# A change to a kernel

A Trainium2 kernel in raw Bass. Each change is traced through the code before it is run; then its result is given, and at the end why.

## The inputs

From the reference program:

~~~python
D_MODEL = 1024
BATCH = 1
SEQ = 512
DEPTH = 2
GRID_W = 64
CTX_LEN = 256
N_MIXERS = 2
N_ATTN_LAYERS = (DEPTH + 1) // 2
N_GLA_LAYERS = DEPTH // 2
ALPHA = (2.0 * DEPTH) ** 0.25
BETA = (8.0 * DEPTH) ** -0.25
LN_EPS = 1e-5
DIFF_HEADS = 8
DIFF_HEAD_DIM = D_MODEL // DIFF_HEADS // 2
Q_BLOCK = 128
ROPE_BASE = 10000.0
ROT_FREQS = DIFF_HEAD_DIM // 4
GLA_HEADS = 4
GLA_DK = D_MODEL // 2 // GLA_HEADS
GLA_DV = D_MODEL // GLA_HEADS
GLA_GATE_RANK = 16
GLA_TAU = 16.0
GLA_CHUNK = 64
N_EXPERTS = 16
N_GROUPS = 4
EXPERTS_PER_GROUP = N_EXPERTS // N_GROUPS
TOP_K = 2
D_EXPERT = D_MODEL // 2
MOE_BLOCK = 128
kernel_name = 'hybrid_diffattn_gla_grouped_moe_prefix'
_drawn_inputs = setup_inputs
def setup_inputs(seed: int = 0) -> dict:
    key = jax.random.key(seed)
    ks = jax.random.split(key, 24)
    def nrm(k, shape, scale):
        return jax.random.normal(k, shape, jnp.float32) * scale
    dk_tot = GLA_HEADS * GLA_DK
    dv_tot = GLA_HEADS * GLA_DV
    return {
        'x': nrm(ks[0], (BATCH, SEQ, D_MODEL), 1.0),
        'c': nrm(ks[1], (BATCH, D_MODEL), 1.0),
        'ctx': nrm(ks[2], (BATCH, CTX_LEN, D_MODEL), 1.0),
        'c_ctx': nrm(ks[3], (D_MODEL,), 1.0),
        'ada_w': nrm(ks[4], (DEPTH, D_MODEL, 6 * D_MODEL), D_MODEL ** -0.5),
        'ada_b': nrm(ks[5], (DEPTH, 6 * D_MODEL), 0.02),
        'ln_g': 1.0 + nrm(ks[6], (DEPTH, 2, D_MODEL), 0.02),
        'ln_b': nrm(ks[7], (DEPTH, 2, D_MODEL), 0.02),
        'attn_w_qkv': nrm(ks[8], (N_ATTN_LAYERS, D_MODEL, 3 * D_MODEL), D_MODEL ** -0.5),
        'attn_w_o': nrm(ks[9], (N_ATTN_LAYERS, D_MODEL, D_MODEL), BETA * D_MODEL ** -0.5),
        'attn_lambda': nrm(ks[10], (N_ATTN_LAYERS, 4, DIFF_HEAD_DIM), 0.1),
        'attn_subln_g': 1.0 + nrm(ks[11], (N_ATTN_LAYERS, 2 * DIFF_HEAD_DIM), 0.02),
        'gla_w_in': nrm(ks[12], (N_GLA_LAYERS, D_MODEL, 2 * dk_tot + 2 * dv_tot), D_MODEL ** -0.5),
        'gla_wg_down': nrm(ks[13], (N_GLA_LAYERS, 2, D_MODEL, GLA_GATE_RANK), D_MODEL ** -0.5),
        'gla_wg_up': nrm(ks[14], (N_GLA_LAYERS, 2, GLA_GATE_RANK, dk_tot), GLA_GATE_RANK ** -0.5),
        'gla_bg': nrm(ks[15], (N_GLA_LAYERS, 2, dk_tot), 0.1),
        'gla_norm_g': 1.0 + nrm(ks[16], (N_GLA_LAYERS, GLA_DV), 0.02),
        'gla_w_o': nrm(ks[17], (N_GLA_LAYERS, dv_tot, D_MODEL), BETA * dv_tot ** -0.5),
        'router_w': nrm(ks[18], (D_MODEL, N_EXPERTS), D_MODEL ** -0.5),
        'router_b': nrm(ks[19], (N_EXPERTS,), 0.01),
        'moe_w_gate': nrm(ks[20], (DEPTH, N_EXPERTS, D_MODEL, D_EXPERT), D_MODEL ** -0.5),
        'moe_w_up': nrm(ks[21], (DEPTH, N_EXPERTS, D_MODEL, D_EXPERT), D_MODEL ** -0.5),
        'moe_w_down': nrm(ks[22], (DEPTH, N_EXPERTS, D_EXPERT, D_MODEL), BETA * D_EXPERT ** -0.5),
    }
def setup_inputs(seed=0):
    import zlib
    import numpy as np
    out = dict(_drawn_inputs(seed))
    spreads = {}
    factors = {'attn_subln_g': 4.037, 'gla_bg': 2.956, 'gla_norm_g': 5.367}
    for name, (base, spread) in spreads.items():
        noise = np.random.default_rng([zlib.crc32(name.encode()), seed]).standard_normal(out[name].shape)
        drawn = base * np.exp(spread * noise) if base else spread * noise
        out[name] = jnp.asarray(drawn.astype(out[name].dtype))
    for name, factor in factors.items():
        out[name] = (out[name] * factor).astype(out[name].dtype)
    return out
~~~

## The kernel

This version passes the check below. Parts that the changes do not touch are left out, as marked.

~~~python
from contextlib import ExitStack
import math
import numpy as np
import concourse.bass as bass
from concourse import mybir
ALU = mybir.AluOpType
ACT = mybir.ActivationFunctionType
F32 = mybir.dt.float32
I32 = mybir.dt.int32
AX = mybir.AxisListType
P = 128
D = 1024
KC = D // P
SEQ, CTX = 512, 256
TOK = SEQ + CTX
LT, CT = SEQ // P, CTX // P
# ... lines 17 to 20 left out
GRID_W, ROT = 64, HD // 4
GH, DK, DV = 4, 128, 256
RANK = 16
TAU = 16.0
NE, NG, EPG = 16, 4, 4
FE = D // 2
LAMBDA0 = 0.8 - 0.6 * math.exp(0.0)
SLOT = 4096
RING = 6
MAXB = [(TOK * 2 + NE * (P - 1)) // P, (SEQ * 2 + NE * (P - 1)) // P]
NBMAX = TOK // P
# ... lines 32 to 40 stand in the diff
GLA0 = len(STREAM)
STREAM += [("gla", 1, j) for j in range(6)]
STREAM += [("gap", 1, 0), ("gap", 1, 1)]
STREAM += [("wo", 1, 0), ("wo", 1, 1)]
MOE1 = len(STREAM)
# ... lines 46 to 54 stand in the diff
    "turn_ev": 12,
    "turn_use": 12,
    "y_mm": 6,
    "z_done": 6,
    "bn": 6,
    "ln_sqrt": 6,
    "ln_n": 6,
    "hf_rdy": 6,
    "aff": 1,
    "y_all": 1,
    "scat": 192,
# ... lines 66 to 82 left out
def after(l, name, v):
    return v + (LAYER0_COUNTS[name] if l else 0)
def constants():
# ... lines 86 to 105 left out
    for lv in range(7):
        masks.append((((i[:, None] ^ i[None, :]) >> lv) == 1).astype(np.float32))
# ... lines 108 to 116 left out
def build(nc, a, out, consts, dumps=None):
    dumps = dumps or {}
    stack = ExitStack()
    with stack:
# ... lines 121 to 124 left out
        def dram(name, shape, dt=F32):
            return nc.dram_tensor(name, shape, dt, kind="Internal").ap()
        ring = sb("ring", RING * SLOT)
# ... lines 128 to 138 left out
        hfd = [dram(f"ffn_in{l}", [TILES[l] * P, D]) for l in range(2)]
# ... lines 140 to 152 left out
        bst, mv, sd = take(12), take(2), take(2)
        W2 = take(12)
        bgc = take(8)
        epst = take(1)
        rb = take(16)
        bstot, etot = take(24), take(12)
        ctot = [8, 22]
        routed = [idx32[:, 0:12], idx32[:, 12:24]]
        destI, addrI = routed
        tidI = idx32[:, 24:30]
        idxcur = idx32[:, 30:31]
        zeroI = idx32[:, 31:32]
        slotI = idx32[:, 32:60]
        inclI = idx32[:, 60:76]
        peI = idx32[:, 76:160]
# ... lines 168 to 174 stand in the diff
        const_ld, x_ld, silu_c = sem("const_loaded"), sem("x_loaded"), sem("silu_c_done")
        ada_row = sem("ada_row_ready")
        adab_ld = [sem(f"ada_bias_loaded{i}") for i in range(2)]
        ada_st = [sem(f"ada_row_stored{i}") for i in range(2)]
        modc_ld = [sem(f"mod_cols_loaded{l}") for l in range(2)]
        xt_mm = [sem(f"x_transposed{l}") for l in range(2)]
        ht_l = [sem(f"h_latent_ready{l}") for l in range(2)]
        ht_c = [sem(f"h_context_ready{l}") for l in range(2)]
        S = {}
        for n in ("proj_mm", "qraw", "rot_mm", "rope_cos", "rope_done", "ctx_ev", "v_mm", "v_ev",
                  "sc_mm", "sc_half", "maxed", "exped", "pmix", "at_mm", "at_ev_lo", "at_ev_hi", "o_mm", "o_ev",
# ... lines 186 to 189 left out
                  "tl_exp", "tl_done", "kc_exp", "kc_done", "kc_mm", "kc_ev", "st_mm", "st_ev", "off_mm", "off_ev", "go_mm", "go_ev",
                  "gss", "wz", "pool_ld", "passed", "bg_ld", "xsave_st", "mask_ld", "init", "outst"):
            S[n] = sem(n)
        L = [{n: sem(n) for n in LAYER0_COUNTS}]
        L.append(dict(L[0]))
        for l in range(2):
            L[l].update({n: sem(f"{n}{l}") for n in (
                "tbl", "tok_zero", "idx", "gath",
                "xt", "xt_a", "xt_v", "g_mm", "u_mm", "silu", "gmul", "gt_mm", "gt_ev", "yd_mm", "y_a", "y_v", "y_st", "yfill")})
# ... lines 199 to 232 left out
        QK = A3[:, 0:4096].rearrange("p (h k t) -> p h k t", h=GH, k=2)
# ... lines 234 to 236 left out
        W0, W1 = slot(GLA0 + 6), slot(GLA0 + 7)
        GB = [W[:, 0:2 * TOK].rearrange("p (d t) -> p d t", d=2) for W in (W0, W1)]
        LS = W0[:, 1536:3072].rearrange("p (d t) -> p d t", d=2)
        LVB = [x.rearrange("p (k t) -> p k t", k=2) for x in (W0[:, 3072:4096], W1[:, 1536:2560], W1[:, 2560:3584])]
# ... lines 241 to 253 left out
        def src_of(p):
            kind, l, j = STREAM[p]
            if kind == "ada":
                return a["ada_w"][l].rearrange("(p c) n -> p c n", c=KC)[:, :, j * 512:(j + 1) * 512]
            if kind == "qkv":
                return a["attn_w_qkv"][0].rearrange("(p c) n -> p c n", c=KC)[:, :, j * 512:(j + 1) * 512]
            if kind == "gla":
                return a["gla_w_in"][0].rearrange("(p c) n -> p c n", c=KC)[:, :, j * 512:(j + 1) * 512]
            w = a["attn_w_o"][0] if l == 0 else a["gla_w_o"][0]
            return w.rearrange("(p c) n -> p c n", c=KC)[:, :, j * 512:(j + 1) * 512]
        def used_value(p):
            return PLAIN.index(p) + 1
        vr_tiles = [(j, t) for j, tiles in ((2, NT), (3, NT), (4, LT), (5, LT)) for t in range(tiles)]
        VR_CUT = [len(vr_tiles) * k // 8 for k in range(9)]
# ... lines 268 to 279 stand in the diff
            sp.dma_start(c_raw[:, 0:8], a["c"][0].rearrange("(p c) -> p c", c=KC)).then_inc(const_ld, 16)
            sp.dma_start(c_raw[:, 8:16], a["c_ctx"].rearrange("(p c) -> p c", c=KC)).then_inc(const_ld, 16)
            def load_bias(n):
                _, l, j = STREAM[ADA_ITEMS[n]]
                if n >= 2:
                    sp.wait_ge(ada_row, n - 1)
                sp.dma_start(adab[n % 2], a["ada_b"][l][j * 512:(j + 1) * 512].unsqueeze(0).to_broadcast([2, 512])
                             ).then_inc(adab_ld[n % 2], 16)
            def store_row(n):
# ... lines 289 to 311 stand in the diff
                uw = a["moe_w_up"][l].rearrange("e (p c) n -> p e (c n)", c=KC)
# ... lines 313 to 321 stand in the diff
                issue(p)
                if p == 1:
                    for t in range(NT):
                        src = a["x"][0][t * P:(t + 1) * P, :] if t < LT else a["ctx"][0][(t - LT) * P:(t - LT + 1) * P, :]
                        sp.dma_start(xst[:, t, :], src).then_inc(x_ld, 16)
                    sp.dma_start(cs[:, :], consts[:, 4 * P + 64:4 * P + 64 + 2 * SEQ]).then_inc(S["cs_ld"], 16)
            for l in range(2):
                for p in range(RING if l == 0 else GLA0, MOEBASE[l]):
                    if STREAM[p][0] != "gap":
                        issue(p)
                    if p == ADA_ITEMS[4] + RING - 1:
                        sp.wait_ge(S["o_ev"], 48)
                        load_bias(4)
                        load_bias(5)
                    if p == GLA0:
                        sp.wait_ge(S["rope_done"], 16)
# ... lines 338 to 353 stand in the diff
                    for par in range(2):
                        v = sp.value_load(inclI[0:1, bass.ds(2 * m - 2 + par, 1)], min_val=1, max_val=64)
                        sp.wait_ge(L[l]["yd_mm"], v)
                        issue_expert(l, 2 + par, 2 * m + par)
# ... lines 358 to 364 stand in the diff
                ring_wait(p)
                if n == 0:
                    pe.wait_ge(silu_c, 1)
                else:
                    pe.wait_ge(ada_row, n)
                cw = c_act.rearrange("p (s c) -> p c s", s=2)
                for c in range(KC):
                    mm = pe.matmul(bank[7][0:2, :], cw[:, c, :], w[:, c, :], start=(c == 0), stop=(c == KC - 1))
                mm.then_inc(ring_used, 1)
            def transpose_x(l):
# ... lines 375 to 385 left out
            for n in range(4):
                ada(n)
# ... lines 388 to 392 left out
            for hg in range(2):
                base = 4 + 3 * hg
# ... lines 395 to 401 left out
                for part in range(2):
                    p = base + part
                    ring_wait(p)
                    w = slot(p).rearrange("p (c n) -> p c n", c=KC)
# ... lines 406 to 420 left out
                    pe.sem_inc(ring_used, 1)
                rotate(8 * hg + 7)
                p = base + 2
                ring_wait(p)
                w = slot(p).rearrange("p (c n) -> p c n", c=KC)
# ... lines 426 to 434 left out
                pe.sem_inc(ring_used, 1)
# ... lines 436 to 459 left out
                def turn_probs(k):
# ... lines 461 to 469 left out
                    else:
                        pe.sem_inc(S["at_mm"], 1)
# ... lines 472 to 493 left out
            def mixer_out(l):
                q = turns(l)
                n = TILES[l]
                w0 = [p for p, it in enumerate(STREAM) if it[0] == "wo" and it[1] == l]
                wv = [slot(p).rearrange("p (c n) -> p c n", c=KC) for p in w0]
                src = [oall, R1][l]
                def turn(k):
                    kind, t = q[k]
                    if k >= 1:
                        pe.wait_ge(L[l]["turn_ev"], after(l, "turn_ev", k))
                    if kind == "o":
                        pe.wait_ge(L[l]["on_rdy"], after(l, "on_rdy", t + 1))
                        s = src[:, t, :]
# ... lines 507 to 513 left out
                def use(k):
                    kind, t = q[k]
                    pe.wait_ge(L[l]["turn_ev"], after(l, "turn_ev", k + 1))
                    if kind == "o":
                        if t == 0:
                            ring_wait(w0[0])
                            ring_wait(w0[1])
                        if t >= 2:
                            pe.wait_ge(L[l]["z_done"], after(l, "z_done", t - 1))
                        for h in range(2):
                            for c in range(KC):
                                mm = pe.matmul(bank[4 * (t % 2) + h][:, :], oT[k % 2][:, c, :], wv[h][:, c, :],
                                               start=(c == 0), stop=(c == KC - 1))
# ... lines 527 to 534 stand in the diff
                        for c in range(KC):
                            mm = pe.matmul(bank[6][:, t * 16:(t + 1) * 16], oT[k % 2][:, c, :], rwt[:, c, :],
                                           start=(c == 0), stop=(c == KC - 1), skip_group_check=True)
                        mm.then_inc(L[l]["turn_use"], 1)
                turn(0)
                for k in range(len(q)):
# ... lines 541 to 546 stand in the diff
                tot = RT[:, 96 + n * 16:112 + n * 16]
                pe.wait_ge(L[l]["mask"], after(l, "mask", 1))
                pe.matmul(bank[6][:, 0:n * 16], tri, Mv, start=True, stop=False, skip_group_check=True)
                pe.matmul(bank[6][:, 0:n * 16], ones, PM, start=False, stop=True, skip_group_check=True)
                pe.matmul(bank[5][:, 0:16], ones, tot, start=True, stop=True).then_inc(L[l]["rank_mm"], 1)
            def moe(l):
                E = L[l]
                base = MOEBASE[l]
                def turn(j, first=False):
                    pe.wait_ge(E["gath"], 16 * (j + 1))
                    if not first:
                        pe.wait_ge(E["xt_a"], j)
                        pe.wait_ge(E["xt_v"], j)
                    for c in range(KC):
                        mm = pe.transpose(bank[c // 4][:, (c % 4) * P:(c % 4 + 1) * P],
                                          xrow.rearrange("p (q c) -> p c q", c=KC)[:, c, :], ident)
                    mm.then_inc(E["xt"], 1)
                pe.wait_ge(E["tbl"], 1)
# ... lines 565 to 571 stand in the diff
                    with pe.If(j + 1 < nb):
                        par = pe.value_load(peI[0:1, bass.ds(3 * j, 1)], min_val=0, max_val=1)
# ... lines 574 to 582 stand in the diff
                        w = weights(0, FE)
                        for c in range(KC):
                            mm = pe.matmul(bank[3][:, :], xT[:, c, :], w(c, 0, FE), start=(c == 0), stop=(c == KC - 1))
                        mm.then_inc(E["u_mm"], 1)
                        w = weights(1, FE)
                        for h in range(2):
                            for c in range(KC):
                                mm = pe.matmul(gbank[h], xT[:, c, :], w(c, h * 256, 256), start=(c == 0), stop=(c == KC - 1))
                            mm.then_inc(E["g_mm"], 1)
                        def turn_gate(h):
                            pe.wait_ge(E["gmul"], 2 * j + h + 1)
# ... lines 594 to 596 left out
                        turn_gate(0)
                        turn(j + 1)
                        turn_gate(1)
                        w = weights(2, D)
                        pe.wait_ge(E["y_a"], j + 1)
                        pe.wait_ge(E["y_v"], j + 1)
                        for h in range(2):
                            pe.wait_ge(E["gt_ev"], 2 * j + h + 1)
                            for o in range(2):
                                for c in (2 * h, 2 * h + 1):
                                    mm = pe.matmul(bank[5 + o][:, :], gT[:, c, :], w(c, o * 512, 512), start=(c == 0), stop=(c == 3),
# ... lines 608 to 620 stand in the diff
            transpose_x(1)
            pe.wait_ge(ht_l[1], KC)
            pe.wait_ge(ht_c[1], KC)
            for i in range(8):
                part, h = divmod(i, 4)
                p = GLA0 + part
                if h == 0:
                    ring_wait(p)
                w = slot(p).rearrange("p (c n) -> p c n", c=KC)
                if i >= 2:
                    pe.wait_ge(S["gq_ev"], i - 1)
# ... lines 632 to 641 left out
                if h == 3:
# ... lines 643 to 645 left out
                    pe.sem_inc(ring_used, 1)
# ... lines 647 to 656 left out
            def project(n):
                j, t = vr_tiles[n]
                p = GLA0 + j
                if t == 0:
                    ring_wait(p)
                w = slot(p).rearrange("p (c n) -> p c n", c=KC)
# ... lines 663 to 667 left out
                if n + 1 == len(vr_tiles) or vr_tiles[n + 1][0] != j:
                    pe.wait_ge(S["gv_mm"], n + 1)
                    pe.sem_inc(ring_used, 1)
# ... lines 671 to 679 left out
            def level(h, k):
# ... lines 681 to 685 left out
                src = QK[:, h] if k == 0 else LVB[(7 * h + k - 1) % 3]
                for b in range(4):
                    mm = pe.matmul(bank[4 + lv % 2][:, b * P:(b + 1) * P], src[:, 1, b * P:(b + 1) * P],
                                   src[:, 0, b * P:(b + 1) * P], start=True, stop=True, skip_group_check=True)
# ... lines 690 to 725 left out
            def outputs(h, t):
# ... lines 727 to 733 left out
                for s in range(LT):
                    lhs = SD[h % 2][:, t, :] if s == t else SO[:, OFF.index((s, t)), :]
# ... lines 736 to 739 left out
                pe.matmul(b[:, 0:DV], qb, ST[:, 1, :], start=False, stop=True).then_inc(S["go_mm"], 1)
            gates(0)
            for h in range(GH):
                for k in range(8):
# ... lines 744 to 749 left out
                    elif k < 4:
                        outputs(h - 1, k)
                    elif k == 4:
                        off_diagonal(h, 0)
                        off_diagonal(h, 1)
                    elif k == 5:
                        off_diagonal(h, 2)
                        context_keys(h)
                    elif k == 6:
# ... lines 759 to 769 left out
            moe(1)
        @block.scalar
        def _(act):
# ... lines 773 to 779 left out
            def context_h(l):
                act.wait_ge(modc_ld[l], 16 * 4)
                mvv = modc[l].rearrange("p (v s c) -> p v s c", v=2, s=2)
                for c in range(KC):
                    act.wait_ge(xt_mm[l], c + 1)
                    act.activation(hT[:, c, SEQ:TOK], bank[3 + c % 3][:, 0:CTX], ACT.Identity,
                                   bias=mvv[:, 0, 1, c:c + 1], scale=mvv[:, 1, 1, c:c + 1]).then_inc(ht_c[l], 1)
# ... lines 787 to 789 left out
            for hg in range(2):
# ... lines 791 to 805 left out
                def probs(k):
# ... lines 807 to 815 left out
                    if t < LT:
                        for m in range(2):
                            act.activation(PR[k % 2][:, m, 0:SEQ], (b0, b1)[m][:, :], ACT.Exp, bias=st[:, 4 + m:5 + m],
                                           scale=scale, accum_out=st[:, 6 + 2 * m:7 + 2 * m])
                    for m in range(2):
                        src = b2[:, m * CTX:(m + 1) * CTX] if t < LT else (b0, b1)[m][:, 0:CTX]
                        ins = act.activation(PR[k % 2][:, m, SEQ:TOK], src, ACT.Exp,
                                             bias=st[:, 4 + m:5 + m], scale=scale, accum_out=st[:, 7 + 2 * m:8 + 2 * m])
# ... lines 824 to 851 left out
                probs(0)
                for k in range(len(units)):
                    out(k)
                    if k:
                        square(k - 1)
                    if k + 1 < len(units):
                        probs(k + 1)
                    fin(k)
                square(len(units) - 1)
            act.wait_ge(S["act"], cnt[0])
# ... lines 862 to 879 stand in the diff
            def moe(l):
                E = L[l]
                act.wait_ge(E["tbl"], 1)
                nb = act.value_load(inclI[0:1, NE - 1:NE], min_val=2, max_val=MAXB[l] + 1)
                def turned(j):
                    act.wait_ge(E["xt"], j + 1)
                    act.activation(xT[:, 4:8, :], bank[1][:, :].rearrange("p (c t) -> p c t", c=4), ACT.Copy).then_inc(E["xt_a"], 1)
                act.sem_inc(E["y_a"], 1)
                act.dma_start(ypad[l][(MAXB[l] + 1) * P:, :], X[l][:, 0, :]).then_inc(E["y_st"], 16)
                turned(0)
                with act.Fori(0, MAXB[l]) as j:
                    with act.If(j + 1 < nb):
# ... lines 892 to 895 left out
                        act.wait_ge(E["yd_mm"], j + 2)
# ... lines 897 to 901 left out
                stores = act.value_load(countI[0:1, 0:1], min_val=16, max_val=16 * 28)
                act.wait_ge(E["y_st"], stores)
                act.sem_inc(E["y_all"], 1)
                for t in range(TILES[l]):
                    act.wait_ge(E["bn2"], after(l, "bn2", t + 1))
                    act.activation(sd[:, 1:2], mv[:, 1:2], ACT.Sqrt, bias=epst).then_inc(E["ln2_sqrt"], 1)
            mixer_out(0)
            moe(0)
# ... lines 910 to 929 left out
            def log_sigmoid(h, part):
                if part == 0:
                    if h:
                        act.wait_ge(S["ls_done"], 3 * h)
                    for d in range(2):
                        act.wait_ge(S["gu_mm"], 2 * h + d + 1)
                        bg = bgc[:, 4 * d + h:4 * d + h + 1]
                        act.activation(LS[:, d, 0:SEQ], bank[2 * d][:, :], ACT.Abs, bias=bg)
                        link(act.activation(LS[:, d, SEQ:TOK], bank[2 * d + 1][:, 0:CTX], ACT.Abs, bias=bg))
                else:
                    link(act.activation(LS[:, :, :], LS[:, :, :], ACT.Exp, scale=-1.0))
                    act.activation(LS[:, :, :], LS[:, :, :], ACT.Ln, bias=1.0).then_inc(S["ls_exp"], 1)
# ... lines 942 to 945 left out
            bias = lambda n: bstot[:, n:n + 1]
            def decay_context(h):
# ... lines 948 to 951 left out
                act.activation(KXG[:, 0, :], bf[:, SEQ:TOK], ACT.Exp, scale=-inv, bias=bias(ctot[h % 2]))
                act.activation(KXG[:, 1, :], bb[:, SEQ:TOK], ACT.Exp, scale=-inv, bias=bias(ctot[h % 2] + 1)).then_inc(S["kc_exp"], 1)
            def decay_blocks(h):
# ... lines 955 to 957 left out
                if h >= 2:
                    act.wait_ge(S["go_mm"], 4 * (h - 1))
                act.activation(tl[:, 0, :], bf[:, 0:SEQ], ACT.Exp, scale=inv)
                act.activation(tl[:, 2, :], bb[:, 0:SEQ], ACT.Exp, scale=inv)
                for b in range(4):
                    act.activation(tl[:, 1, b * P:(b + 1) * P], bf[:, b * P:(b + 1) * P], ACT.Exp, scale=-inv, bias=bias(b))
                    act.activation(tl[:, 3, b * P:(b + 1) * P], bb[:, b * P:(b + 1) * P], ACT.Exp, scale=-inv, bias=bias(4 + b))
# ... lines 965 to 967 left out
            def off_diagonal(h, g):
                act.wait_ge(S["off_mm"], 3 * h + g + 1)
                if g == 0 and h:
                    act.wait_ge(S["go_mm"], 4 * h)
# ... lines 972 to 1026 left out
            act.activation(rstd[:, 0:16], ss[:, 0:16], ACT.Sqrt, bias=epst, scale=1.0 / DV).then_inc(S["rms_sqrt"], 1)
            mixer_out(1)
            moe(1)
        @block.vector
        def _(v):
# ... lines 1032 to 1036 left out
            def ada(n):
                j = STREAM[ADA_ITEMS[n]][2]
                v.wait_ge(ring_used, used_value(ADA_ITEMS[n]))
                if n == 4:
                    v.wait_ge(S["o_mm"], 48)
                v.wait_ge(adab_ld[n % 2], 16 * (n // 2 + 1))
                if n >= 2:
                    v.wait_ge(ada_st[n % 2], 16 * (n // 2))
                one = 1.0 if j in (2, 3, 8, 9) else 0.0
                v.scalar_tensor_tensor(adat[n % 2], bank[7][0:2, :], one, adab[n % 2], ALU.add, ALU.add).then_inc(ada_row, 1)
# ... lines 1047 to 1053 left out
            v.memset(epst, EPS).then_inc(S["init"], 1)
            for n in range(4):
                ada(n)
# ... lines 1057 to 1068 left out
            for hg in range(2):
# ... lines 1070 to 1112 left out
                def turned(k):
# ... lines 1114 to 1120 left out
                    else:
                        v.sem_inc(S["at_ev_lo"], 1)
# ... lines 1123 to 1131 left out
            def rms_rows(l):
                nh, w = (HEADS, P) if l == 0 else (GH, DV)
                n = TILES[l]
                src = [oall, R1][l]
                v.wait_ge(S["rms_sqrt"], l + 1)
                link(v.reciprocal(rstd[:, 0:n * nh], rstd[:, 0:n * nh]))
                if l == 0:
                    link(v.tensor_scalar(rstd, rstd, 1.0 - LAMBDA0, None, ALU.mult))
                for t in range(n):
                    o = src[:, t, :].rearrange("p (h w) -> p h w", h=nh)
                    r = rstd[:, t * nh:(t + 1) * nh].unsqueeze(2).to_broadcast([P, nh, w])
                    link(v.tensor_tensor(o, o, r, ALU.mult))
                    g = normg[l].unsqueeze(1).to_broadcast([P, nh, w])
                    if t == 0:
                        v.wait_ge(L[l]["rows_ld"], after(l, "rows_ld", 16))
                    v.tensor_tensor(o, o, g, ALU.mult).then_inc(L[l]["on_rdy"], 1)
            def stats(l, t, x, name_bn, name_sqrt, name_n, col):
                link(v.bn_stats(bst[:, 0:6], x[:, 0:512]))
                link(v.bn_stats(bst[:, 6:12], x[:, 512:1024]))
                v.bn_aggr(mv, bst.rearrange("p (k s) -> p k s", k=2)).then_inc(L[l][name_bn], 1)
                v.wait_ge(L[l][name_bn], after(l, name_bn, t + 1))
                v.wait_ge(L[l][name_sqrt], after(l, name_sqrt, t + 1))
                link(v.reciprocal(sd[:, col:col + 1], sd[:, col:col + 1]))
                v.tensor_scalar(x, x, mv[:, 0:1], sd[:, col:col + 1], ALU.subtract, ALU.mult).then_inc(L[l][name_n], 1)
                v.wait_ge(L[l][name_n], after(l, name_n, t + 1))
            def mixer_norm(l):
                for t in range(TILES[l]):
                    v.wait_ge(L[l]["y_mm"], after(l, "y_mm", t + 1))
                    if t == 0:
                        v.wait_ge(S["xres_ld"], 16 * (NT + (LT if l else 0)))
                    v.wait_ge(L[l]["rows2_ld"], after(l, "rows2_ld", 48 if t < LT else 64))
                    for h in range(2):
                        ins = v.tensor_tensor(Z[:, h * 512:(h + 1) * 512], bank[4 * (t % 2) + h][:, :], gm[:, h * 512:(h + 1) * 512], ALU.mult)
                    ins.then_inc(L[l]["z_done"], 1)
                    v.wait_ge(L[l]["z_done"], after(l, "z_done", t + 1))
# ... lines 1167 to 1172 stand in the diff
                m = n * 16
                Mv, PM, aff = RT[:, 0:m], RT[:, 96:112 + m], RT[:, 208:208 + m]
                sel, rk, tmp = RT[:, 304:304 + m], RT[:, 400:400 + m], RT[:, 496:496 + m]
                gs, gk, gt = RT[:, 592:592 + 4 * n], RT[:, 616:616 + 4 * n], RT[:, 640:640 + 4 * n]
                AB = RT[:, 664:664 + 2 * m]
                t2 = RT[:, 856:856 + 2 * m]
                big = RT[:, 1048:1496]
                f1, f2, f3, f4 = (RT[:, 1496 + 12 * i:1496 + 12 * i + 2 * n] for i in range(4))
                nbk, incl, excl = RT[:, 1560:1576], RT[:, 1576:1592], RT[:, 1592:1608]
                E28, P28, pet = RT[:, 1608:1636], RT[:, 1636:1664], RT[:, 1664:1748]
                def rank4(s, r, t, groups):
# ... lines 1184 to 1218 left out
            def route_2(l):
                n = TILES[l]
# ... lines 1221 to 1269 left out
                v.tensor_copy(inclI, incl).then_inc(E["tbl"], 1)
            def moe(l):
                E = L[l]
                v.wait_ge(E["tbl"], 1)
                nb = v.value_load(inclI[0:1, NE - 1:NE], min_val=2, max_val=MAXB[l] + 1)
# ... lines 1275 to 1277 left out
                v.sem_inc(E["y_v"], 1)
                turned(0)
                with v.Fori(0, MAXB[l]) as j:
                    with v.If(j + 1 < nb):
# ... lines 1282 to 1290 left out
                        v.wait_ge(E["yd_mm"], j + 2)
                        v.wait_ge(E["y_st"], 16 * (j + 1))
                        v.tensor_copy(ysb[:, 512:1024], bank[6][:, :]).then_inc(E["y_v"], 1)
                n = TILES[l]
                for t in range(n):
                    x = X[l][:, t, :]
                    ya, yb = yab[l][2 * (t % 2)], yab[l][2 * (t % 2) + 1]
                    v.wait_ge(E[f"ya_ld{t % 2}"], after(l, f"ya_ld{t % 2}", 32 * (t // 2 + 1)))
                    if t == 0:
                        v.wait_ge(E["rows3_ld"], after(l, "rows3_ld", 48))
                    if t == LT:
                        v.wait_ge(E["rows3_ld"], after(l, "rows3_ld", 64))
                    link(v.tensor_scalar(ya, ya, W2[:, t:t + 1], None, ALU.mult))
                    link(v.scalar_tensor_tensor(ya, yb, W2[:, n + t:n + t + 1], ya, ALU.mult, ALU.add))
                    v.tensor_tensor(ya, ya, gm, ALU.mult).then_inc(E["z2_done"], 1)
# ... lines 1306 to 1321 stand in the diff
            v.wait_ge(ht_l[1], KC)
            v.wait_ge(S["mask_ld"], 16)
            def log_sigmoid(h, d):
                gb = GB[h % 2]
                v.wait_ge(S["ls_exp"], h + 1)
                bg = bgc[:, 4 * d + h:4 * d + h + 1]
                v.tensor_scalar(gb[:, d, 0:SEQ], bank[2 * d][:, :], bg, 0.0, ALU.add, ALU.min)
                link(v.tensor_scalar(gb[:, d, SEQ:TOK], bank[2 * d + 1][:, 0:CTX], bg, 0.0, ALU.add, ALU.min))
                link(v.tensor_tensor(LS[:, d, :], gb[:, d, :], LS[:, d, :], ALU.subtract))
                for o, w in [(b * P, P) for b in range(4)] + [(SEQ, CTX)]:
                    src, dst = LS[:, d, o:o + w], gb[:, d, o:o + w]
                    if d:
                        src, dst = src[:, ::-1], dst[:, ::-1]
                    one = ones[:, 0:1].to_broadcast([P, w])
                    ins = v.tensor_tensor_scan(dst, one, src, 0.0, ALU.mult, ALU.add)
# ... lines 1337 to 1359 left out
            def diag(h, k):
# ... lines 1361 to 1364 left out
                if k == 0:
                    if h >= 2:
                        v.wait_ge(S["go_mm"], 4 * (h - 1))
# ... lines 1368 to 1376 left out
            def decay_blocks(h):
# ... lines 1378 to 1385 left out
                for n, src in enumerate((kf[:, 0, :], qf[:, 3, :], kb[:, 3, :], qb[:, 0, :],
                                         qf[:, 1, :], qf[:, 2, :], qf[:, 3, :], qb[:, 0, :], qb[:, 1, :], qb[:, 2, :])):
                    dst = VARO[:, n, :] if n < 4 else VARD[h % 2][:, n - 4, :]
                    ins = v.tensor_scalar(dst, src, etot[:, n:n + 1], None, ALU.mult)
                ins.then_inc(S["tl_done"], 1)
            def outputs(h, t):
                v.wait_ge(S["go_mm"], 4 * h + t + 1)
# ... lines 1393 to 1419 left out
            rms_rows(1)
# ... lines 1421 to 1423 left out
            moe(1)
        @block.gpsimd
        def _(g):
# ... lines 1427 to 1436 left out
            def mod_cols(l, n):
                for k in (n - 1, n):
                    g.wait_ge(ada_st[k % 2], 16 * (k // 2 + 1))
# ... lines 1440 to 1451 left out
            def row(l, s, vec):
                return bcast_row(modd[l][s, vec * D:(vec + 1) * D], D)
            def mixer_rows(l):
                E = L[l]
                w = (P, DV)[l]
                gsrc = (a["attn_subln_g"][0], a["gla_norm_g"][0])[l]
                g.dma_start(normg[l], gsrc.unsqueeze(0).to_broadcast([P, w])).then_inc(E["rows_ld"], 16)
                g.dma_start(rwt, a["router_w"].rearrange("(p c) e -> p c e", c=KC)).then_inc(S["routerw_ld"], 16)
                for t in range(TILES[l]):
                    src = xsave[t * P:(t + 1) * P, :] if l else (
# ... lines 1462 to 1472 stand in the diff
                    x = X[l][:, t, :]
                    hf = HF[t % 2]
                    g.wait_ge(E["ln_n"], after(l, "ln_n", t + 1))
                    if t == 0:
                        g.wait_ge(E["rows2_ld"], after(l, "rows2_ld", 48))
                        g.wait_ge(E["lgk"], after(l, "lgk", 32))
                    if t == LT:
                        g.wait_ge(E["lgk"], after(l, "lgk", 64))
                    link(g.tensor_tensor(x, x, lng, ALU.mult))
                    link(g.tensor_tensor(x, x, lnb, ALU.add))
                    if t >= 2:
                        g.wait_ge(E[f"hf_st{t % 2}"], after(l, f"hf_st{t % 2}", 16 * (t // 2)))
                        g.wait_ge(E["turn_mm"], after(l, "turn_mm", turns(l).index(("r", t - 2)) + 1))
# ... lines 1486 to 1494 left out
            def dispatch(l):
                E = L[l]
                n = TILES[l]
# ... lines 1498 to 1507 left out
            def moe(l):
                E = L[l]
                n = TILES[l]
                nb = g.value_load(inclI[0:1, NE - 1:NE], min_val=2, max_val=MAXB[l] + 1)
                def passed():
                    g.sem_inc(S["passed"], 1)
# ... lines 1514 to 1533 left out
                if l == 0:
                    for k in (10, 11):
                        g.wait_ge(ada_st[k % 2], 16 * (k // 2 + 1))
# ... lines 1537 to 1540 left out
                fills = g.value_load(countI[0:1, 1:2], min_val=16, max_val=16 * 28)
# ... lines 1542 to 1550 left out
                for t in range(n):
# ... lines 1552 to 1565 left out
                    elif t < LT:
# ... lines 1567 to 1571 left out
            moe(0)
            mod_cols(1, 23)
            link(g.memset(wdn, 0.0))
            g.sem_inc(S["wz"], 1)
# ... lines 1576 to 1581 left out
            g.sem_inc(S["wz"], 1)
# ... lines 1583 to 1599 left out
            g.wait_ge(S["go_mm"], 16)
# ... lines 1601 to 1604 left out
            moe(1)
# ... lines 1606 to 1609 left out
def kernel(**inputs):
# ... lines 1611 to 1614 left out
    for name in _INS:
        arr = np.ascontiguousarray(inputs[name])
        arrays[f"in_{name}"] = arr
        aps[name] = nc.dram_tensor(f"in_{name}", arr.shape, mybir.dt.from_np(arr.dtype), kind="ExternalInput").ap()
    table = constants()
    arrays["constants"] = table
    const_ap = nc.dram_tensor("constants", table.shape, F32, kind="ExternalInput").ap()
    out = nc.dram_tensor("out", (1, SEQ, D), F32, kind="ExternalOutput").ap()
# ... lines 1623 to 1625 left out
~~~

## The check

Each version is built for the chip and then run in the instruction-level simulator with its race detector on. The run must end, and the outputs must be finite and agree with the reference within bounds. A version can fail by a data race, a semaphore race, a deadlock, NaN or inf, wrong values, a read of memory that it has not written, or a refusal by the build. The simulator fills memory that was never written with NaN and refuses most reads of bytes that still belong to an earlier tile.

## Change 1, to the kernel above

~~~diff
--- before.py
+++ after.py
@@ -32,9 +32,9 @@
 TILES = [NT, LT]
 STREAM = [("ada", 0, j) for j in range(4)]
 STREAM += [("qkv", 0, 2 * part + hg) for hg in range(2) for part in range(3)]
-STREAM += [("ada", 0, j) for j in range(4, 10)]
+STREAM += [("ada", 0, 4), ("ada", 0, 5)]
 STREAM += [("wo", 0, 0), ("wo", 0, 1)]
-STREAM += [("ada", 0, 10), ("ada", 0, 11)]
+STREAM += [("ada", 0, j) for j in range(6, 12)]
 STREAM += [("ada", 1, j) for j in range(12)]
 MOE0 = len(STREAM)
 STREAM += [("moe", 0, i) for i in range(3 * NE)]
@@ -46,9 +46,22 @@
 STREAM += [("moe", 1, i) for i in range(3 * NE)]
 MOEBASE = [MOE0, MOE1]
 ADA_ITEMS = [p for p, it in enumerate(STREAM) if it[0] == "ada"]
-PLAIN = [p for p, it in enumerate(STREAM) if it[0] not in ("moe", "gap")]
+PLAIN = [p for p, it in enumerate(STREAM) if it[0] in ("ada", "qkv", "gla")]
+ADA_AFTER = [(6, 7), (8, 9), (10, 11, 12), (13, 14, 15), (16, 17, 18), (19,)]
+EXPERT_SLOTS = [[0, 1, 4, 5, 2, 3], [2, 3, 0, 1, 4, 5]]
+def slot_of(p):
+    if p < MOE0:
+        return p % RING if p < 4 + 6 + 6 else (4, 5, 2, 3)[(p - 16) % 4]
+    if p < GLA0:
+        return EXPERT_SLOTS[0][(p - MOE0) % RING]
+    if p < MOE1:
+        return EXPERT_SLOTS[0][(p - GLA0) % RING]
+    return EXPERT_SLOTS[1][(p - MOE1) % RING]
+SLOT_OF = [slot_of(p) for p in range(len(STREAM))]
 def loads(p):
-    return sum(STREAM[q][0] != "gap" for q in range(p % RING, p + 1, RING))
+    return sum(SLOT_OF[q] == SLOT_OF[p] and STREAM[q][0] != "gap" for q in range(p + 1))
+def before(p):
+    return max(q for q in range(p) if SLOT_OF[q] == SLOT_OF[p])
 LAYER0_COUNTS = {
     "on_rdy": 6,
     "turn_mm": 12,
@@ -168,7 +181,7 @@
         countI = idx32[:, 188:190]
         zfill = idx32[:, 160:188]
         def slot(p):
-            s = p % RING
+            s = SLOT_OF[p]
             return ring[:, s * SLOT:(s + 1) * SLOT]
         ring_ld = [sem(f"ring_loaded{i}") for i in range(RING)]
         ring_used = sem("ring_used")
@@ -268,12 +281,12 @@
         def attn_units():
             return [(hb, t) for hb in range(4) for t in range(NT)]
         def turns(l):
-            n, q = TILES[l], []
+            n, lag, q = TILES[l], 3 - l, []
             for t in range(n):
                 q.append(("o", t))
-                if t >= 2:
-                    q.append(("r", t - 2))
-            return q + [("r", n - 2), ("r", n - 1)]
+                if t >= lag:
+                    q.append(("r", t - lag))
+            return q + [("r", t) for t in range(n - lag, n)]
         @block.sync
         def _(sp):
             sp.dma_start(cst[:, :], consts[:, 0:4 * P + 64]).then_inc(const_ld, 16)
@@ -289,23 +302,29 @@
                 _, l, j = STREAM[ADA_ITEMS[n]]
                 sp.wait_ge(ada_row, n + 1)
                 sp.dma_start(modd[l][:, j * 512:(j + 1) * 512], adat[n % 2]).then_inc(ada_st[n % 2], 16)
+            def free(p):
+                q = before(p)
+                kind, l, j = STREAM[q]
+                if kind == "moe":
+                    if j % 3 == 0:
+                        v = sp.value_load(inclI[0:1, j // 3:j // 3 + 1], min_val=1, max_val=64)
+                        sp.wait_ge(L[l]["yd_mm"], v)
+                elif kind == "gap":
+                    sp.wait_ge(S["go_mm"], 16)
+                elif kind == "wo":
+                    last = turns(l).index(("o", TILES[l] - 1))
+                    sp.wait_ge(L[l]["turn_use"], after(l, "turn_use", last + 1))
+                else:
+                    sp.wait_ge(ring_used, used_value(q))
+                if kind == "ada":
+                    n = ADA_ITEMS.index(q)
+                    store_row(n)
+                    if n + 2 < len(ADA_ITEMS) and n not in (2, 3):
+                        load_bias(n + 2)
             def issue(p):
                 if p >= RING:
-                    q = p - RING
-                    kind, l, j = STREAM[q]
-                    if kind == "moe":
-                        e = j // 3
-                        if j % 3 == 0:
-                            v = sp.value_load(inclI[0:1, e:e + 1], min_val=1, max_val=64)
-                            sp.wait_ge(L[l]["yd_mm"], v)
-                    else:
-                        sp.wait_ge(ring_used, used_value(q))
-                        if kind == "ada":
-                            n = ADA_ITEMS.index(q)
-                            store_row(n)
-                            if n >= 4 or n < 2:
-                                load_bias(n + 2)
-                sp.dma_start(slot(p), src_of(p) if STREAM[p][0] != "moe" else None).then_inc(ring_ld[p % RING], 16)
+                    free(p)
+                sp.dma_start(slot(p), src_of(p) if STREAM[p][0] != "moe" else None).then_inc(ring_ld[SLOT_OF[p]], 16)
             def issue_expert(l, e_static, e):
                 p = MOEBASE[l] + 3 * e_static
                 gw = a["moe_w_gate"][l].rearrange("e (p c) n -> p e (c n)", c=KC)
@@ -313,9 +332,9 @@
                 dw = a["moe_w_down"][l].rearrange("e (c p) n -> p e c n", c=4)
                 for i, w in enumerate((uw, gw)):
                     src = w[:, bass.ds(e, 1), :].rearrange("p e n -> p (e n)")
-                    sp.dma_start(slot(p + i), src).then_inc(ring_ld[(p + i) % RING], 16)
+                    sp.dma_start(slot(p + i), src).then_inc(ring_ld[SLOT_OF[p + i]], 16)
                 src = dw[:, bass.ds(e, 1), :, :].rearrange("p e c n -> p (e c) n")
-                sp.dma_start(slot(p + 2).rearrange("p (c n) -> p c n", c=4), src).then_inc(ring_ld[(p + 2) % RING], 16)
+                sp.dma_start(slot(p + 2).rearrange("p (c n) -> p c n", c=4), src).then_inc(ring_ld[SLOT_OF[p + 2]], 16)
             load_bias(0)
             load_bias(1)
             for p in range(RING):
@@ -338,16 +357,7 @@
                         sp.dma_start(cs[:, :], consts[:, 4 * P + 64 + 2 * SEQ:NCONST]).then_inc(S["mask_ld"], 16)
                 for e in range(2):
                     for i in range(3):
-                        q = MOEBASE[l] + 3 * e + i - RING
-                        if STREAM[q][0] == "gap":
-                            sp.wait_ge(S["go_mm"], 16)
-                            continue
-                        sp.wait_ge(ring_used, used_value(q))
-                        if STREAM[q][0] == "ada":
-                            n = ADA_ITEMS.index(q)
-                            store_row(n)
-                            if n + 2 < len(ADA_ITEMS):
-                                load_bias(n + 2)
+                        free(MOEBASE[l] + 3 * e + i)
                     issue_expert(l, e, e)
                 sp.wait_ge(L[l]["tbl"], 1)
                 with sp.Fori(1, NE // 2) as m:
@@ -358,7 +368,7 @@
         @block.tensor
         def _(pe):
             def ring_wait(p):
-                pe.wait_ge(ring_ld[p % RING], 16 * loads(p))
+                pe.wait_ge(ring_ld[SLOT_OF[p]], 16 * loads(p))
             def ada(n):
                 p = ADA_ITEMS[n]
                 w = slot(p).rearrange("p (c n) -> p c n", c=KC)
@@ -527,8 +537,6 @@
                         mm.then_inc(L[l]["y_mm"], 1)
                         pe.wait_ge(L[l]["y_mm"], after(l, "y_mm", t + 1))
                         pe.sem_inc(L[l]["turn_use"], 1)
-                        if t == n - 1:
-                            pe.sem_inc(ring_used, 2)
                     else:
                         if t == 0:
                             pe.wait_ge(S["routerw_ld"], 16 * (l + 1))
@@ -541,6 +549,9 @@
                     if k + 1 < len(q):
                         turn(k + 1)
                     use(k)
+                    if l == 0 and q[k][0] == "o":
+                        for m in ADA_AFTER[q[k][1]]:
+                            ada(m)
             def ranks(l):
                 n = TILES[l]
                 Mv, PM = RT[:, 0:n * 16], RT[:, 96:96 + n * 16]
@@ -565,7 +576,7 @@
                 pe.sem_inc(E["yd_mm"], 1)
                 nb = pe.value_load(inclI[0:1, NE - 1:NE], min_val=2, max_val=MAXB[l] + 1)
                 turn(0, True)
-                sl = [(base + i) % RING for i in range(3)]
+                sl = EXPERT_SLOTS[l]
                 uses = [loads(base + i) - 1 for i in range(3)]
                 uses1 = [loads(base + 3 + i) - 1 for i in range(3)]
                 with pe.Fori(0, MAXB[l]) as j:
@@ -574,9 +585,9 @@
                         h0 = pe.value_load(peI[0:1, bass.ds(3 * j + 1, 1)], min_val=0, max_val=16 * 17)
                         h1 = pe.value_load(peI[0:1, bass.ds(3 * j + 2, 1)], min_val=0, max_val=16 * 17)
                         def weights(i, cols):
-                            step = 3 * SLOT if sl[i] < 3 else -3 * SLOT
+                            step = (sl[i + 3] - sl[i]) * SLOT
                             pe.wait_ge(ring_ld[sl[i]], h0 + 16 * uses[i])
-                            pe.wait_ge(ring_ld[(sl[i] + 3) % RING], h1 + 16 * uses1[i])
+                            pe.wait_ge(ring_ld[sl[i + 3]], h1 + 16 * uses1[i])
                             return lambda c, o, n: ring[:, bass.ds(sl[i] * SLOT + par * step + c * cols + o, n)]
                         pe.wait_ge(E["xt_a"], j + 1)
                         pe.wait_ge(E["xt_v"], j + 1)
@@ -608,13 +619,13 @@
                                                    skip_group_check=True)
                         mm.then_inc(E["yd_mm"], 1)
             pe.wait_ge(S["o_ev"], 48)
-            for n in range(4, 10):
+            for n in range(4, 6):
                 ada(n)
             mixer_out(0)
-            for n in (10, 11):
+            for n in (20, 21):
                 ada(n)
             ranks(0)
-            for n in range(12, 24):
+            for n in (22, 23):
                 ada(n)
             moe(0)
             pe.wait_ge(L[0]["xfin"], NT)
@@ -862,18 +873,18 @@
             act.wait_ge(S["init"], 1)
             act.activation(rstd, ss, ACT.Sqrt, bias=epst, scale=1.0 / P).then_inc(S["rms_sqrt"], 1)
             def mixer_out(l):
-                sq = 0
-                for k, (kind, t) in enumerate(turns(l)):
-                    if kind == "r":
-                        act.wait_ge(L[l]["bn"], after(l, "bn", t + 1))
-                        act.activation(sd[:, 0:1], mv[:, 1:2], ACT.Sqrt, bias=epst).then_inc(L[l]["ln_sqrt"], 1)
-                        sq += 1
+                q = turns(l)
+                for k in range(len(q)):
                     act.wait_ge(L[l]["turn_mm"], after(l, "turn_mm", k + 1))
                     if k >= 2:
                         act.wait_ge(L[l]["turn_use"], after(l, "turn_use", k - 1))
                     act.activation(oT[k % 2][:, 0:4, :], bank[2][:, :].rearrange("p (c t) -> p c t", c=4), ACT.Copy)
                     act.activation(oT[k % 2][:, 4:8, :], bank[3][:, :].rearrange("p (c t) -> p c t", c=4), ACT.Copy
                                    ).then_inc(L[l]["turn_ev"], 1)
+                    if k and q[k - 1][0] == "o":
+                        t = q[k - 1][1]
+                        act.wait_ge(L[l]["bn"], after(l, "bn", t + 1))
+                        act.activation(sd[:, 0:1], mv[:, 1:2], ACT.Sqrt, bias=epst).then_inc(L[l]["ln_sqrt"], 1)
                 n = TILES[l]
                 act.wait_ge(L[l]["turn_use"], after(l, "turn_use", len(turns(l))))
                 act.activation(RT[:, 208:208 + n * 16], bank[6][:, 0:n * 16], ACT.Sigmoid).then_inc(L[l]["aff"], 1)
@@ -1167,6 +1178,9 @@
                     x = X[l][:, t, :]
                     link(v.scalar_tensor_tensor(x, x, ALPHA, Z, ALU.mult, ALU.add))
                     stats(l, t, x, "bn", "ln_sqrt", "ln_n", 0)
+                    if l == 0:
+                        for n in ADA_AFTER[t]:
+                            ada(n)
             def route(l):
                 n = TILES[l]
                 E = L[l]
@@ -1306,16 +1320,15 @@
                     v.wait_ge(E["z2_done"], after(l, "z2_done", t + 1))
                     link(v.scalar_tensor_tensor(x, x, ALPHA, ya, ALU.mult, ALU.add))
                     stats(l, t, x, "bn2", "ln2_sqrt", "ln2_n", 1)
-            for n in range(4, 10):
+            for n in range(4, 6):
                 ada(n)
-                if n == 5:
-                    rms_rows(0)
+            rms_rows(0)
             mixer_norm(0)
+            for n in (20, 21):
+                ada(n)
             route(0)
-            for n in (10, 11):
-                ada(n)
             route_2(0)
-            for n in range(12, 24):
+            for n in (22, 23):
                 ada(n)
             moe(0)
             latent_h(1)
@@ -1462,11 +1475,14 @@
                         a["x"][0][t * P:(t + 1) * P, :] if t < LT else a["ctx"][0][(t - LT) * P:(t - LT + 1) * P, :])
                     g.dma_start(X[l][:, t, :], src).then_inc(S["xres_ld"], 16)
                 if l == 0:
-                    for k in (8, 9):
+                    for k in (4, 5):
                         g.wait_ge(ada_st[k % 2], 16 * (k // 2 + 1))
                 g.dma_start(gm, row(l, 0, 2)).then_inc(E["rows2_ld"], 16)
                 g.dma_start(lng, bcast_row(a["ln_g"][l, 0], D)).then_inc(E["rows2_ld"], 16)
                 g.dma_start(lnb, bcast_row(a["ln_b"][l, 0], D)).then_inc(E["rows2_ld"], 16)
+                if l == 0:
+                    for k in (8, 9):
+                        g.wait_ge(ada_st[k % 2], 16 * (k // 2 + 1))
                 g.dma_start(scf, row(l, 0, 4)).then_inc(E["lgk"], 16)
                 g.dma_start(shf, row(l, 0, 3)).then_inc(E["lgk"], 16)
                 for t in range(TILES[l]):
~~~

### Trace

1. Hunks in order.
- Stream: `wo` moves to p 12, 13; layer-0 `ada` to p 10, 11 and 14..19; layer 1 stays p 20..31, so MOE0=32, GLA0=80, MOE1=90.
- `PLAIN` loses `wo`; `slot_of`, `before`, `ADA_AFTER`, `EXPERT_SLOTS` are new; `loads` and `slot()` follow.
- `turns`: lag 3 for layer 0, 2 for layer 1.
- Sync: `free(p)` replaces the inline waits (`ring_used`, `yd_mm`, `go_mm`) and adds one on `turn_use` for `wo`; `ring_ld` is indexed by `SLOT_OF`.
- PE: `ring_wait`, `ada` inside `mixer_out` (bank 7), `weights` steps; `sem_inc(ring_used, 2)` removed.
- ACT: the LN sqrt is placed after the copies of turn k.
- DVE: `ada(n)` inside `mixer_norm`; 20, 21 before `route`, 22, 23 after `route_2`.
- GpSimd: waits on `ada_st` split into (4,5) for `gm` and (8,9) for `scf`, `shf`.

2. Slots. p 12, 13 get 0, 1; 14, 15 get 2, 3; 16..31 cycle 4, 5, 2, 3. So before(16)=10, before(17)=11, before(18)=14, before(20)=16, before(31)=27. MOE0: p 32..37 take 0, 1, 4, 5, 2, 3 with predecessors 12, 13, 28, 29, 30, 31. GLA: 80..85 take 0, 1, 4, 5, 2, 3; gaps 86, 87 take 0, 1; `wo` 88, 89 take 4, 5. MOE1: 90..95 take 2, 3, 0, 1, 4, 5 with predecessors 84, 85, 86, 87, 88, 89. Each slot has one owner at a time. W0 and W1 are `slot(GLA0 + 6)`, `slot(GLA0 + 7)`, still the slots of GLA parts 0 and 1, as the predecessors 80 and 81 show.

3. Does the ring count still agree? `PLAIN` indexes p 0..11 as 0..11, then p 14 as 12, through p 31 as 29. PE runs ada 0..3, six qkv, ada 4, 5, then 6..19 in the mixer, 20, 21, 22, 23: stream order. `used_value(14)`=13 is the increment of ada(6). The removed `wo` increments leave both the list and PE together.

4. The freeing of `wo`. Layer 0 turns: o0 o1 o2 o3 r0 o4 r1 o5 r2 r3 r4 r5. The last o has index 7, so sync waits `turn_use` 8. PE does `pe.wait_ge(L[l]["y_mm"], ...)` before that `sem_inc`, so the matmuls reading slots 0, 1 are finished. Layer 1: o0 o1 o2 r0 o3 r1 r2 r3, index 4, plus 12: 17. Both are reachable and tight enough.

5. Expert addressing. Layer 0 pairs sl[i], sl[i+3] are (0,5), (1,2), (4,3): steps 5, 1, -1 slots. Layer 1: (2,1), (3,4), (0,5): steps -1, 1, 5. With par in 0..1 the highest start is slot 5, inside six. `issue_expert(l, 2 + par, ...)` lands at index 6+3*par+i, mod 6 the same slots. p 32 has loads 0, 6, 12, 32, so uses=3, and PE waits h0 + 48 on `ring_ld[0]`; consistent. GLA freeing: p 80 follows p 74, j=42, waiting for expert 14; 81, 82 are 43, 44; p 83 follows j=45, waiting for expert 15.

6. Biases and stores. At p 16 `free` finds n=4: store 4, then load_bias(6), which waits `ada_row` 5. p==15 still issues biases 4, 5, and n 2, 3 are excluded, so none is doubled. At p 31 n=19 loads 21; p 34, 35 load 22, 23; p 36, 37 load none. DVE ada(n) waits `adab_ld[n % 2]` at 16*(n//2+1) and the store of n-2, so `adat` and `adab` are guarded.

7. Can the interleave deadlock at the first tile? PE: turn(0), turn(1), use(0), ada(6), ada(7). ada(7) waits `ada_row` 7, DVE ada(6), which follows stats(0), which needs `ln_sqrt` 1. ACT gives it at k=1 after `turn_mm` 2, already issued before use(0), and after `bn` 1. DVE's `y_mm` 1 came from use(0). `rows2_ld` 48 needs only stores 4, 5 (sync p 16, 17, free from ada 4, 5). The cycle closes open.

8. o1: turn(2), use(1), ada(8), ada(9). p 16, 17 are loaded. ada(9) needs DVE ada(8), after stats(1); ACT k=2 has `turn_mm` 3 and `turn_use` 1. Bias 8 arrives at p 18, freed by ada(6). o2: turn(3), use(2) with `z_done` 1, then 10, 11, 12; p 20 is freed by n=8. Good.

9. Why lag 3, and does r0 get its data? At k=3, turn(4)=r0 needs HF from GpSimd t=0, which waits `lgk` 32, which waits stores 8, 9. Those are issued at p 20, 21 and need `ada_row` 9 and 10, met by DVE after tile 1. No dependence on turn(4): closed. Columns: vec 2 is j 4, 5; vec 3 and 4 are j 6..9; the 16*5 counts on both `ada_st` cover n 6, 7, 8, 9. `row` therefore reads written bytes.

10. Middle: o3 has ada 13..15; ada(14) needs stats(3), so ACT k=4, `turn_mm` 5 (r0), issued before use(3). o4 at k=5: turn(6)=r1 needs GpSimd t=1. ada(17) needs stats(4), which needs `rows2_ld` 64. The line that reloads `gm` for the context is left out; it must sit before GpSimd waits `ln_n` 5. GpSimd t=3 waits `turn_mm` 7, which is turn(6), issued before use(5), and `ln_n` 4, already met. So iteration 3 finishes without tile 4.

11. Last: o5 at k=7: turn(8)=r2 needs HF t=2 (`turn_mm` 5). ada(19) waits `ada_row` 19, DVE ada(18) of tile 4. stats(5) gets its sqrt at ACT k=8, with `turn_mm` 9 and `turn_use` 7. Then r3..r5: GpSimd t=4 waits `turn_mm` 9, t=5 waits 10; both precede. In layer 1 the sqrt falls at k=1, 2, 3 and 5, with `bn` 4 after o3's use at index 4, while turn(5)=r1 needs only `ln_n` 2. No loop.

12. PSUM bank 7 now runs beside the mixer. Shown mixer banks: y in 4*(t%2)+h, that is 0, 1, 4, 5; turns in 2, 3; router in 6. PE ada(n) waits `ada_row` n, so DVE has read bank 7 before the next write. The Trainium skill's PSUM page makes a PE write against a VectorE access in one bank and quadrant a collision; that wait keeps them apart.

13. `sd` and `mv`: ACT's sqrt waits `bn` t+1, and DVE ends `stats` by waiting `ln_n` before the next `bn_aggr`, so a single column suffices.

14. After the mixer: PE ada 20, 21, ranks, 22, 23; DVE ada 20, 21, route, route_2, 22, 23. PE ada(22) waits `ada_row` 22, from DVE ada(21), before the mask. p 30, 31 were freed by n=18, 19. Sync at p 32 waits `turn_use` 8, already past. No stall. A first expert still loads after the store of 20.

15. Whether `adat`, `adab` share bytes with a mixer buffer stands in left-out lines. In the old order biases 10 and 11 lay in `adab` through the mixer, which speaks against it for `adab`; for `adat` no shown line decides.

16. Weighing. No wait is found unreachable, no slot is overwritten early and no bank is doubled. The riskiest new access is ada's bank 7 and its ring slots inside the mixer, closed by `pe.wait_ge(ada_row, n)` and by `free`'s `ring_used` wait. The remaining doubt is in hidden aliases. The forecast is a pass.

Verdict before the run: it passes the check (chance of passing: 86 in 100).

### Result

The version passed the check.

## Why change 1 passed

A near version deadlocked:

~~~text
DeadlockException: Deadlock detected!
simulate(): machine quiescent with 39 timeline(s) still parked — deadlock:
  core 0 I-121: parked on SemWait { wait: SyncWait { sync_type: semaphore, id: 110, ant_name: Some("ada_row_ready"), wait_mode: sem_ge_imm, wait_value: Some(7), wait_reg: None }, receive_overhead_ns: 0 }
  core 0 I-1949: parked on SemWait { wait: SyncWait { sync_type: semaphore, id: 110, ant_name: Some("ada_row_ready"), wait_mode: sem_ge_imm, wait_value: Some(7), wait_reg: None }, receive_overhead_ns: 29 }
[cut]
~~~

From that version to this one:

~~~diff
--- before.py
+++ after.py
@@ -874,10 +874,6 @@
             act.activation(rstd, ss, ACT.Sqrt, bias=epst, scale=1.0 / P).then_inc(S["rms_sqrt"], 1)
             def mixer_out(l):
-                sq = 0
-                for k, (kind, t) in enumerate(turns(l)):
-                    if kind == "r":
-                        act.wait_ge(L[l]["bn"], after(l, "bn", t + 1))
-                        act.activation(sd[:, 0:1], mv[:, 1:2], ACT.Sqrt, bias=epst).then_inc(L[l]["ln_sqrt"], 1)
-                        sq += 1
+                q = turns(l)
+                for k in range(len(q)):
                     act.wait_ge(L[l]["turn_mm"], after(l, "turn_mm", k + 1))
                     if k >= 2:
@@ -886,4 +882,8 @@
                     act.activation(oT[k % 2][:, 4:8, :], bank[3][:, :].rearrange("p (c t) -> p c t", c=4), ACT.Copy
                                    ).then_inc(L[l]["turn_ev"], 1)
+                    if k and q[k - 1][0] == "o":
+                        t = q[k - 1][1]
+                        act.wait_ge(L[l]["bn"], after(l, "bn", t + 1))
+                        act.activation(sd[:, 0:1], mv[:, 1:2], ACT.Sqrt, bias=epst).then_inc(L[l]["ln_sqrt"], 1)
                 n = TILES[l]
                 act.wait_ge(L[l]["turn_use"], after(l, "turn_use", len(turns(l))))
~~~

The place most likely to break was the cycle made by running `ada` inside the layer-0 mixer.

After `use(0)`, PE runs `ada(6)` and `ada(7)`. `pe.wait_ge(ada_row, n)` with n=7 needs DVE's `ada(6)`, which follows `stats(0)`, and that waits for `ln_sqrt` 1 from ACT. ACT now issues this sqrt at k=1, under `if k and q[k - 1][0] == "o":`. It needs `turn_mm` 2, sent by `turn(1)` before `use(0)`, and `bn` 1.

The near version tied the sqrt to `if kind == "r":`. With lag 3 the turns begin o0 o1 o2 o3 r0, so the first sqrt stood at k=4. ACT first had to pass k=2, which waits for `turn_mm` 3. PE sends that in `turn(2)`, after `ada(7)`.

The message shows two waits for `ada_row_ready` 7. Likely they are PE's `ada(7)` and sync's `store_row(6)`, which waits n+1=7. The message names no engine, and the rest is cut.

The rule comes from the code: each engine's stream is in order, so the increment a wait needs must not stand behind that wait through another engine. Behaviour on a chip: not run.

The trace in hindsight. Step 7 decided it: it walks PE, DVE and ACT around the `ada_row` 7 cycle and finds the sqrt at k=1.

One step has false words. Step 11: "turn(5)=r1 needs only ln_n 2"; in the code GpSimd's t=0 also waits for `rows2_ld` and `lgk` before that row, and none of these depends on `bn` 4, so its conclusion stands.

Step 10 rested on a left-out line for the `gm` reload, and step 15 on left-out lines for `adat` and `adab`. The pass settles both for the simulator: `rows2_ld` 64 was reached and no alias was reported. The remaining slot, turn, bias and semaphore counts recompute as written.

To carry over. When work that waits on another engine is moved into a pipelined loop, or the loop's lag grows, follow each new wait through every engine at the first trip. Check that the increment it needs is issued at a turn already sent.
